# A change to a kernel

A Trainium2 kernel in Tile for eight cores. Each change is traced through the code before it is run; then its result is given, and at the end why.

## The inputs

From the reference program:

~~~python
D_MODEL = 1024
BATCH = 1
SEQ = 512
DEPTH = 2
GRID_W = 64
CTX_LEN = 256
HEAD_DIM = 64
ATT_HEADS = (D_MODEL // 2) // HEAD_DIM
ATT_KV_HEADS = ATT_HEADS // 4
ATT_GROUP = ATT_HEADS // ATT_KV_HEADS
ATT_WIDTH = ATT_HEADS * HEAD_DIM
KV_WIDTH = ATT_KV_HEADS * HEAD_DIM
WINDOW = 128
BLOCK = 128
ROPE_BASE = 10000.0
RWKV_HEADS = (D_MODEL // 2) // HEAD_DIM
RWKV_WIDTH = RWKV_HEADS * HEAD_DIM
DECAY_LORA = 64
ICLR_LORA = 64
GATE_LORA = 128
MLP_HIDDEN = 4 * D_MODEL
N_EVEN = (DEPTH + 1) // 2
N_ODD = DEPTH // 2
NORM_EPS = 1e-6
GN_EPS = 64e-5
ATT_SPLITS = (ATT_WIDTH, KV_WIDTH, KV_WIDTH)
RWKV_SPLITS = (RWKV_WIDTH, RWKV_WIDTH, RWKV_WIDTH, DECAY_LORA, DECAY_LORA, ICLR_LORA, ICLR_LORA, GATE_LORA)
ATT_IN_WIDTH = ATT_WIDTH + 2 * KV_WIDTH
RWKV_IN_WIDTH = 3 * RWKV_WIDTH + 2 * DECAY_LORA + 2 * ICLR_LORA + GATE_LORA
AB_IN_WIDTH = ATT_IN_WIDTH + RWKV_IN_WIDTH
MIX_WIDTH = ATT_WIDTH + RWKV_WIDTH
F32 = jnp.float32
~~~

The reference program's inputs, by name, type and shape, before any split over the cores:

~~~text
x: bfloat16 [1, 512, 1024]
c: bfloat16 [1, 1024]
ctx: bfloat16 [1, 256, 1024]
c_ctx: bfloat16 [1024]
mod_w: bfloat16 [2, 1024, 6144]
mod_b: bfloat16 [2, 6144]
norm_g: bfloat16 [2, 4, 1024]
mlp_w1: bfloat16 [2, 1024, 4096]
mlp_w2: bfloat16 [2, 4096, 1024]
ab_w_in: bfloat16 [1, 1024, 2688]
ab_w_out: bfloat16 [1, 1024, 1024]
att_sink: bfloat16 [1, 8]
rwkv_mu: bfloat16 [1, 1920]
rwkv_w0: bfloat16 [1, 2, 512]
rwkv_w2: bfloat16 [1, 2, 64, 512]
rwkv_a0: bfloat16 [1, 2, 512]
rwkv_a2: bfloat16 [1, 2, 64, 512]
rwkv_g2: bfloat16 [1, 128, 512]
rwkv_kk: bfloat16 [1, 512]
rwkv_ka: bfloat16 [1, 512]
rwkv_rk: bfloat16 [1, 8, 64]
rwkv_ln_w: bfloat16 [1, 512]
rwkv_ln_b: bfloat16 [1, 512]
conv_w_in: bfloat16 [1, 1024, 3072]
conv_w: bfloat16 [1, 3, 1024]
conv_w_out: bfloat16 [1, 1024, 1024]
~~~

## The kernel

This version passes the check below. Parts that the changes do not touch are left out, as marked.

~~~python
from contextlib import ExitStack
import numpy as np
import ml_dtypes
import concourse.bass as bass
import concourse.tile as tile
from concourse import mybir
from concourse.kernels.custom_comms import mesh
BF = mybir.dt.bfloat16
F32 = mybir.dt.float32
AF = mybir.ActivationFunctionType
OP = mybir.AluOpType
AX = mybir.AxisListType
G8 = [list(range(8))]
ALL = ("core_a", "core_b", "hbm")
EXPM05 = 0.6065306597126334
NCH = 12
SC0 = 256
def input_shard_spec():
    return {
        "mlp_w1": (None, None, ALL),
        "mlp_w2": (None, ALL, None),
        "rwkv_w0": (None, None, ALL),
# ... lines 23 to 39 left out
    ident = np.eye(128)
# ... lines 41 to 47 left out
    ones_d = np.full((128, 128), 1.0 / 1024)
# ... lines 49 to 51 left out
    cent2 = np.concatenate([cent, cent], 0)
    j64 = np.full((128, 64), 1.0 / 64)
# ... lines 54 to 82 left out
def kernel(tc, ins, outs, dbg=None):
    nc = tc.nc
    V, A, T, P, SP = nc.vector, nc.scalar, nc.tensor, nc.gpsimd, nc.sync
# ... lines 86 to 91 left out
    with ExitStack() as base:
        pp = base.enter_context(tc.psum_pool(name="ps", bufs=5))
        ppa = base.enter_context(tc.psum_pool(name="psa", bufs=1))
        pools = []
        def push(name):
            st = ExitStack()
            base.push(st)
            pools.append((st.enter_context(tc.sbuf_pool(name=name, bufs=1, reuse_waits="tile")), st))
        def pop():
            pools.pop()[1].close()
        cnt = [0]
        def ST(shape, dt, name, tag=None, at=-1):
            return pools[at][0].tile(shape, dt, name=name, tag=tag or name)
# ... lines 105 to 108 left out
        def bank(dt=F32):
            cnt[0] += 1
            return pp.tile([128, 512 if dt == F32 else 1024], dt, name=f"bk{cnt[0]}", tag="bk")
        def dump(name, ap):
            if dbg is not None and name in dbg:
                SP.dma_start(out=dbg[name], in_=ap)
# ... lines 115 to 118 left out
        C = lambda n: con[:, coff[n][0]:coff[n][1]]
# ... lines 120 to 127 left out
        for t_ in (PR1, PR2, W2B, A2B):
# ... lines 129 to 144 left out
        WLO = ST([128, 8, 384], BF, "WLO", at=1)
        WH = ST([128, 8, 6, 64], BF, "WH", at=1)
        modA = ST([128, 8, 256], BF, "modA")
        P.dma_start(out=PRc[0:8, :], in_=ins["c"].rearrange("o (k p) -> (o k) p", p=128))
        P.dma_start(out=PRc[8:16, :], in_=ins["c_ctx"].rearrange("(k p) -> k p", p=128))
        P.dma_start(out=con[:, 0:128], in_=c_dram[:, 0:128])
        SP.dma_start(out=x96[0:64, :], in_=ins["x"][0, bass.ds(pid * 64, 64), :])
        SP.dma_start(out=x96[64:96, :], in_=ins["ctx"][0, bass.ds(pid * 32, 32), :])
        A.dma_start(out=modA[:], in_=mw0[:, :, bass.ds(pida * 256, 256)])
        SP.dma_start(out=xh[0:1, :], in_=ins["x"][0, bass.ds((pid * 64 + 511) % 512, 1), :])
        SP.dma_start(out=xh[1:2, :], in_=ins["x"][0, bass.ds((pid * 64 + 64) % 512, 1), :])
        A.dma_start(out=xh[2:3, :], in_=ins["ctx"][0, bass.ds((pida * 32 + 255) % 256, 1), :])
        A.dma_start(out=xh[3:4, :], in_=ins["ctx"][0, bass.ds((pida * 32 + 32) % 256, 1), :])
        SP.dma_start(out=WLO[:], in_=wab[:, :, 2304:2688])
        P.dma_start(out=PR1[0:64, :], in_=ins["norm_g"].rearrange("l i (k p) -> (l i k) p", p=128))
        P.dma_start(out=PR1[64:112, :], in_=ins["mod_b"][0:1].rearrange("l (t p) -> (l t) p", p=128))
        SP.dma_start(out=hm[:], in_=h_dram[bass.ds(pid, 1), :].to_broadcast([128, 2]))
        mu = ins["rwkv_mu"]
        SP.dma_start(out=PR2[51:54, :], in_=mu[:, 1536:1920].rearrange("o (g c) -> (o g) c", g=3))
# ... lines 164 to 168 left out
        SP.dma_start(out=PR2[54:57, 64:128], in_=mug[:, bass.ds(pid * 64, 64)])
        SP.dma_start(out=PR2[0:48, :], in_=ins["mod_b"][1:2].rearrange("l (t p) -> (l t) p", p=128))
        SP.dma_start(out=PR2[48:51, :], in_=ins["conv_w"][0])
        r2 = lambda row: PR2[row:row + 1, :].rearrange("o (g c) -> o g c", g=2)
        SP.dma_start(out=r2(57), in_=ins["rwkv_w0"])
        SP.dma_start(out=r2(58), in_=ins["rwkv_a0"])
        b2 = lambda ap: ap.unsqueeze(1).to_broadcast([1, 2, 64])
        SP.dma_start(out=r2(59), in_=b2(ins["rwkv_kk"]))
        SP.dma_start(out=r2(60), in_=b2(ins["rwkv_ka"]))
        SP.dma_start(out=r2(61), in_=b2(ins["rwkv_rk"][0]))
        SP.dma_start(out=PR2[62:63, 64:128], in_=ins["rwkv_ln_w"])
        SP.dma_start(out=PR2[63:64, 64:128], in_=ins["rwkv_ln_b"])
# ... lines 181 to 189 left out
        WO = ST([128, 8, 1024], BF, "WO", at=0)
        W1 = [ST([128, 8, 512], BF, "W1_0", at=0), None]
        Wm2 = [ST([128, 4, 1024], BF, "Wm2_0", at=0), None]
        def order(ins_, *prev):
            for p_ in prev:
                tc.add_manual_dep(ins_.ins, p_.ins.name, mybir.DependencyInfo(mybir.DependencyClass.NoSync, mybir.DependencyReason.DATA),
                                  reason="issue order")
            return ins_
        def behind(dma, other):
            tc.add_manual_dep(dma.ins, other.ins.name, mybir.DependencyInfo(mybir.DependencyClass.Sync, mybir.DependencyReason.DATA),
                              reason="loads of later stages leave the DMA engines to the first exchanges")
        def loads2(ins_):
            for i in (0, 1):
                behind(SP.dma_start(out=WH[:, :, i, :], in_=wab[:, :, bass.ds(offs[i], 64)]), ins_)
            behind(SP.dma_start(out=con[:, 128:], in_=c_dram[:, 128:]), ins_)
            for i in (4, 5):
                behind(SP.dma_start(out=WH[:, :, i, :], in_=wab[:, :, bass.ds(offs[i], 64)]), ins_)
            behind(SP.dma_start(out=rope[:], in_=r_dram[:, :]), ins_)
            behind(SP.dma_start(out=G2[:], in_=ins["rwkv_g2"][0]), ins_)
            behind(SP.dma_start(out=sinkb[:], in_=ins["att_sink"].to_broadcast([128, 1])), ins_)
        def loads3(ins_):
            behind(SP.dma_start(out=modB0[:], in_=mw0[:, :, bass.ds(pid * 512 + 2048, 512)]), ins_)
            behind(SP.dma_start(out=modB1[:], in_=mw1[:, :, bass.ds(pid * 768, 768)]), ins_)
            wo_v = ins["ab_w_out"][0].rearrange("(h r p) d -> h p r d", h=2, p=64)
            for h in range(2):
                behind(SP.dma_start(out=WO[h * 64:h * 64 + 64], in_=wo_v[h]), ins_)
            behind(SP.dma_start(out=W1[0][:], in_=ins["mlp_w1"][0].rearrange("(k p) n -> p k n", p=128)), ins_)
            behind(SP.dma_start(out=Wm2[0][:], in_=ins["mlp_w2"][0].rearrange("(k p) n -> p k n", p=128)), ins_)
        ident = C("ident")
        epsc = ST([128, 4], F32, "epsc", at=0)
# ... lines 220 to 222 left out
        FULL, LO, HI = slice(0, 128), slice(0, 64), slice(64, 128)
        D2 = ((0, LO), (1, HI))
        pb = bank(BF)
# ... lines 226 to 281 left out
        def colize(PR, name):
            pb = bank(BF)
            T.transpose(pb[:, 0:128], PR[:], ident)
            t = ST([128, 128], F32, name, at=0)
            V.tensor_copy(t[:], pb[:, 0:128])
            return t
# ... lines 288 to 295 left out
        for c, src, sl in ((0, msgL[0], slice(1, 65)), (0, msgL[1], slice(1, 65)), (1, msgC, slice(67, 99)),
# ... lines 297 to 300 left out
            E = V
# ... lines 302 to 341 left out
        last_mm = []
        def proj(i, ctx=True):
            pl = bank()
            pc = bank() if ctx else None
            for k in range(8):
                mm_ = T.matmul(pl[:], WH[:, k, i:i + 2, :], hT[:, k, 256:768], start=(k == 0), stop=(k == 7))
                if k == 0:
                    order(mm_, lmm)
                if ctx:
                    mm_ = T.matmul(pc[:, 0:256], WH[:, k, i:i + 2, :], hT[:, k, 0:256], start=(k == 0), stop=(k == 7))
            last_mm.append(mm_)
            return pl, pc
        def mix(E, dst, buf, mi, lo, hi):
            prm = ST([128, 770], BF, f"prm{mi}", tag=f"prm{mi}")
            tmp = ST([128, 770], BF, f"tmp{mi}", tag=f"tmp{mi}")
            E.tensor_scalar(prm[HI, lo:hi], buf[HI, lo + 1:hi + 1], mus[HI, 0, mi:mi + 1], None, OP.mult)
            E.tensor_tensor(tmp[HI, lo:hi], buf[HI, lo:hi], buf[HI, lo + 2:hi + 2], OP.add)
            E.tensor_scalar(tmp[HI, lo:hi], tmp[HI, lo:hi], mus[HI, 1, mi:mi + 1], None, OP.mult)
            E.tensor_tensor(dst[:, -512:], tmp[HI, 258:770], prm[HI, 258:770], OP.add)
            if lo == 0:
                E.tensor_tensor(dst[:, 0:256], tmp[HI, 0:256], prm[HI, 0:256], OP.add)
        QK = ST([128, 512], BF, "QK")
        KA = ST([64, 768], BF, "KA")
        RD = ST([128, 512], BF, "RD")
        KD = ST([128, 768], BF, "KD")
        VM = ST([128, 768], BF, "VM")
# ... lines 368 to 390 left out
        sq = ST([128, 768], BF, "sqk")
# ... lines 392 to 411 left out
        A.activation(e3[LO], inc[LO], AF.Exp, scale=EXPM05)
        A.activation(e3[HI], exc[HI], AF.Exp, scale=-EXPM05)
        A.activation(e2[LO], exc[LO], AF.Exp, scale=-EXPM05)
        A.activation(e2[HI], inc[HI], AF.Exp, scale=EXPM05)
# ... lines 416 to 444 left out
        AR = ST([128, 12, 2, 64], BF, "AR")
# ... lines 446 to 460 left out
        xl = ST([128, 512], F32, "xl", at=0)
        pb = bank(BF)
# ... lines 463 to 465 left out
        dg = ST([128, 3, 128], BF, "dg", at=0)
        for i in range(3):
            V.tensor_scalar(dg[:, i, :], ident, pcol(48 + i), None, OP.mult)
        XW = ST([128, 12, 128], BF, "XW")
        BT = ST([128, 12, 64], BF, "BT")
        KT = ST([128, 12, 64], BF, "KT")
        VT = ST([128, 12, 64], BF, "VT")
        def tposes(src, dst, sc=1.0):
            pb = bank(BF)
            for n in range(12):
                for d, s in D2:
                    i_, id_ = src(n, s)
                    T.transpose(pb[s, n * 64:n * 64 + 64], i_, id_)
            A.activation(dst, w3(pb[:, 0:768]), AF.Copy, scale=sc)
# ... lines 480 to 490 left out
        GR = ((0, 4), (4, 8), (8, 12))
# ... lines 492 to 552 left out
        for (a, b) in GR:
            p1 = bank()
            for n in range(a, b):
                for d, s in D2:
                    T.matmul(p1[s, (n - a) * 64:(n - a) * 64 + 64], AkT[s, n, :], VT[s, n, :], start=True, stop=True)
            A.activation(XW[:, a:b, 64:128], v4(p1, b - a, 64), AF.Copy)
        level(2)
        level(3)
        level(4)
        UF = uu[1]
        WU = ST([128, 12, 128], BF, "WU")
        for g in range(3):
            p1 = bank()
            for j in range(4):
                n = g * 4 + j
                for d, s in D2:
                    T.matmul(p1[s, j * 128:j * 128 + 128], UF[s, n, :], XW[s, n, :], start=True, stop=True)
            if g != 1:
                A.activation(WU[:, g * 4:g * 4 + 4, :], v4(p1, 4, 128), AF.Copy)
            else:
                V.tensor_copy(WU[:, g * 4:g * 4 + 4, :], v4(p1, 4, 128))
        GT = ST([128, 12, 64], BF, "GT")
        NT = ST([128, 12, 64], F32, "NT")
        step_of = {n: i for i, n in enumerate(ob)}
        for (a, b) in GR:
            p1 = bank()
            for n in range(a, b):
                for d, s in D2:
                    T.matmul(p1[s, (n - a) * 64:(n - a) * 64 + 64], WU[s, n, 0:64], BT[s, n, :], start=True, stop=False)
                    T.matmul(p1[s, (n - a) * 64:(n - a) * 64 + 64], ident[s, s], ident[s, s], start=False, stop=True)
            A.activation(GT[:, a:b, :], v4(p1, b - a, 64), AF.Copy)
        for (a, b) in GR:
            p1 = bank()
            for i in range(a, b):
                for d, s in D2:
                    n = i if d == 0 else ob[i]
                    sl = slice((i - a) * 64, (i - a) * 64 + 64)
                    T.matmul(p1[s, sl], BT[s, n, :], WU[s, n, 64:128], start=True, stop=False)
                    T.matmul(p1[s, sl], KT[s, n, :], VT[s, n, :], start=False, stop=True)
            V.tensor_tensor(NT[:, a:b, :], v4(p1, b - a, 64),
                            Dst[:, a:b].unsqueeze(2).to_broadcast([128, b - a, 64]), OP.mult)
        Q = ST([128, 8, 64], BF, "Q")
        p1 = bank()
        for j in range(8):
            for d, s in D2:
                T.matmul(p1[s, j * 64:j * 64 + 64], WU[s, 4 + j, 0:64], RbT[s, j, :], start=True, stop=False)
                T.matmul(p1[s, j * 64:j * 64 + 64], ident[s, s], AR[s, 4 + j, 1, :], start=False, stop=True)
        A.activation(Q[:], v4(p1, 8, 64), AF.Copy)
        MB = [ST([128, 48], F32, f"MB{l}", at=0) for l in range(2)]
# ... lines 602 to 619 left out
        SS = ST([128, 12, 64], BF, "SS")
        mixT = ST([128, 512], BF, "mixT", at=0)
        VA = ST([128, 6, 64], BF, "VA")
        QR = ST([64, 512], BF, "QR")
# ... lines 624 to 626 left out
        def rope_part():
            pw = ppa.tile([128, 512], F32, name="pw", tag="tp")
            T.matmul(pw[:], C("perm"), QK[:], start=True, stop=True)
            t1 = ST([128, 512], BF, "t1")
            t2 = ST([128, 512], BF, "t2")
            P.tensor_tensor(t1[:], QK[:], rope[:, 0:512], OP.mult)
            V.tensor_tensor(t2[:], pw[:], rope[:, 512:1024], OP.mult)
            P.tensor_tensor(QR[:], t1[LO, :], t2[LO, :], OP.add)
            P.tensor_tensor(KA[:, 256:768], t1[HI, :], t2[HI, :], OP.add)
            V.tensor_copy(sinkf[:], sinkb[:])
            V.tensor_scalar(nsink[:], sinkb[:], -1.0, None, OP.mult)
            pb = ppa.tile([128, 1024], BF, name="pva", tag="tp")
            for j in range(6):
                o = 1 + j * 128 if j < 2 else 259 + (j - 2) * 128
                T.transpose(pb[:, j * 64:j * 64 + 64], bufv[LO, o:o + 128], ident[LO, LO])
            A.activation(VA[:], pb[:, 0:384].rearrange("p (n c) -> p n c", c=64), AF.Copy)
        def segs_of(b):
            return [0, 1] + [2 + j for j in range(max(0, b - 1), min(3, b + 1) + 1)]
        def att1(b):
            segs = segs_of(b)
            sc = ppa.tile([128, 1024], F32, name=f"sc{b}", tag="sc")
            q = QR[:, b * 128:(b + 1) * 128]
            T.matmul(sc[:, 0:256], q, KA[:, 0:256], start=True, stop=True)
            for bk in range(2):
                sg_ = [x for x in range(2, len(segs)) if x // 4 == bk]
# ... lines 652 to 655 left out
                mk = [x for x in sg_ if segs[x] - 2 != b]
                T.matmul(sc[:, c0:c1], q, KA[:, k0:k0 + c1 - c0], start=True, stop=not mk)
                for x in mk:
                    m_ = C("mprev") if segs[x] - 2 < b else C("mnext")
                    T.matmul(sc[:, x * 128:(x + 1) * 128], ident, m_, start=False, stop=(x == mk[-1]))
            mx = ST([128, 4], F32, f"mx{b}")
            w = 128 * len(segs)
            order(V.tensor_reduce(mx[:, 0:1], sc[:, 0:w], AX.X, OP.max), ar_)
            V.tensor_scalar(mx[:, 1:2], mx[:, 0:1], -0.125, nsink[:], OP.mult, OP.min)
            att[b] = (sc, mx, w, segs)
        def att2(b):
            sc, mx, w, segs = att[b]
            pt = ST([128, 640], BF, f"pt{b}", tag=f"pt{b % 2}")
            A.activation(pt[:, 0:w], sc[:, 0:w], AF.Exp, scale=0.125, bias=mx[:, 1:2], accum_out=mx[:, 2:3])
            A.activation(mx[:, 3:4], sinkf[:], AF.Exp, bias=mx[:, 1:2])
            att[b] = (pt, mx, w, segs)
        def att3(b):
            pt, mx, w, segs = att[b]
            V.tensor_tensor(mx[:, 2:3], mx[:, 2:3], mx[:, 3:4], OP.add)
            V.reciprocal(mx[:, 3:4], mx[:, 2:3])
            V.tensor_scalar(pt[:, 0:w], pt[:, 0:w], mx[:, 3:4], None, OP.mult)
            pb = ppa.tile([128, 1024], BF, name=f"ptp{b}", tag="tp")
            for x in range(len(segs)):
                T.transpose(pb[:, x * 128:(x + 1) * 128], pt[:, x * 128:(x + 1) * 128], ident)
            ptT = ST([128, 640], BF, f"ptT{b}", tag=f"ptT{b % 2}")
            A.activation(ptT[:, 0:w], pb[:, 0:w], AF.Copy)
            att[b] = (ptT, segs)
        def att4(b):
            ptT, segs = att[b]
            po = ppa.tile([128, 512], F32, name=f"po{b}", tag="tp")
            for x, sgm in enumerate(segs):
                T.matmul(po[LO, 0:128], VA[:, sgm, :], ptT[:, x * 128:(x + 1) * 128], start=(x == 0), stop=(x == len(segs) - 1))
            A.activation(mixT[LO, b * 128:(b + 1) * 128], po[LO, 0:128], AF.Copy)
        glw = ST([128, 512], F32, "glw")
        bvg = ST([128, 512], F32, "bvg")
        rk_ = ST([128, 512], BF, "rk_")
        gate = ST([128, 512], F32, "gate")
        def gate1():
            sgg = lg[:, :, 2, 0:64]
            pg = bank()
            T.matmul(pg[HI, :], G2[:], sgg, start=True, stop=True)
            A.activation(gate[HI, :], pg[HI, :], AF.Copy)
            A.activation(glw[HI, :], pg[HI, :], AF.Copy, scale=pr2[HI, 62:63])
            P.tensor_tensor(rk_[:], kdir[:, 256:768], RD[:], OP.mult)
        def gate2():
            rkb = ST([128, 64], BF, "rkb")
            V.tensor_copy(rkb[:], pcol(61).to_broadcast([128, 64]))
            pbn = bank()
            T.matmul(pbn[HI, :], rkb[:], rk_[:], start=True, stop=True)
            A.activation(bvg[HI, :], pbn[HI, :], AF.Copy)
            P.tensor_tensor(bvg[HI, :], bvg[HI, :], VM[HI, 256:768], OP.mult)
            P.tensor_scalar(bvg[HI, :], bvg[HI, :], pr2[HI, 63:64], None, OP.add)
            P.tensor_tensor(bvg[HI, :], bvg[HI, :], gate[HI, :], OP.mult)
        side = [rope_part, lambda: att1(0), lambda: (att2(0), gate1()), lambda: (att3(0), att1(1)), lambda: (att2(1), att4(0)),
                lambda: (att3(1), att1(2)), lambda: (att2(2), att4(1), gate2()), lambda: (att3(2), att1(3)),
                lambda: (att2(3), att4(2)), lambda: att3(3), lambda: att4(3)]
        V.tensor_copy(SS[:, 1, :], NT[:, 0, :])
        py = bank()
        def emit_py(st):
            for d, s in D2:
                n = st if d == 0 else ob[st]
                j = n - 4
                sl = slice(j * 64, j * 64 + 64)
                T.matmul(py[s, sl], WU[s, n, 64:128], RbT[s, j, :], start=True, stop=False)
                T.matmul(py[s, sl], VT[s, n, :], RkT[s, j, :], start=False, stop=False)
                T.matmul(py[s, sl], SS[s, st, :], Q[s, j, :], start=False, stop=True)
        side[0]()
        for i in range(1, 11):
            p1 = bank()
            for d, s in D2:
                n = i if d == 0 else ob[i]
                T.matmul(p1[s, 0:64], GT[s, n, :], SS[s, i, :], start=True, stop=True)
            V.scalar_tensor_tensor(SS[:, i + 1, :], p1[:, 0:64], Dst[:, i:i + 1], NT[:, i, :], OP.mult, OP.add)
            side[i]()
            if i >= 3:
                emit_py(i + 1)
        Y = ST([128, 512], BF, "Y")
        ysq = ST([128, 512], BF, "ysq")
        lv = ST([128, 512], F32, "lv")
        yn = ST([128, 512], F32, "yn")
        pyc, pv_ = bank(), bank()
        H2 = (slice(0, 256), slice(256, 512))
        for h in H2:
            A.activation(Y[:, h], py[:, h], AF.Copy)
            T.matmul(pyc[HI, h], C("cent2"), Y[:, h], start=True, stop=True)
        for h in H2:
            A.activation(ysq[HI, h], pyc[HI, h], AF.Square)
            T.matmul(pv_[HI, h], C("j64")[HI, :], ysq[HI, h], start=True, stop=True)
            V.tensor_tensor(yn[HI, h], pyc[HI, h], glw[HI, h], OP.mult)
        for h in H2:
            A.activation(lv[HI, h], pv_[HI, h], AF.Ln, bias=epsc[HI, 1:2])
            A.activation(lv[HI, h], lv[HI, h], AF.Exp, scale=-0.5)
            V.tensor_tensor(yn[HI, h], yn[HI, h], lv[HI, h], OP.mult)
            V.tensor_tensor(mixT[HI, h], yn[HI, h], bvg[HI, h], OP.add)
        dump("mixT", mixT[:])
        pop()
        pop()
        push("p2")
        CW = ST([128, 8, 3, 128], BF, "CW")
        cwv = ins["conv_w_in"][0].rearrange("(k p) (g c) -> p k g c", p=128, g=3)
        for g in range(3):
            SP.dma_start(out=CW[:, :, g, :], in_=cwv[:, :, g, bass.ds(pid * 128, 128)])
        CO = ST([128, 8, 1024], BF, "CO")
        SP.dma_start(out=CO[:], in_=ins["conv_w_out"][0].rearrange("(r p) d -> p r d", p=128))
        W1[1] = ST([128, 8, 512], BF, "W1_1")
        Wm2[1] = ST([128, 4, 1024], BF, "Wm2_1")
        SP.dma_start(out=W1[1][:], in_=ins["mlp_w1"][1].rearrange("(k p) n -> p k n", p=128))
        SP.dma_start(out=Wm2[1][:], in_=ins["mlp_w2"][1].rearrange("(k p) n -> p k n", p=128))
        cu = ST([128, 514], BF, "cu")
        V.memset(cu[:, 0:1], 0.0)
        V.memset(cu[:, 513:514], 0.0)
        kb = lambda v, n=8: v.unsqueeze(2).to_broadcast([128, n, 64])
        tb = lambda v, n=8: v.unsqueeze(1).to_broadcast([128, n, 64])
        k3 = lambda t: t.rearrange("p (k t) -> p k t", t=64)
        HK = (slice(0, 256), slice(256, 512))
        GS = (gvec["sm", 0], gvec["sa", 1], gvec["sm", 1])
        GV = (gvec["ga", 0], gvec["gm", 0], gvec["ga", 1], gvec["gm", 1])
        SH = (mv(0, 3), mv(1, 0), mv(1, 3))
        gvgs, shb = [], []
        for i in range(3):
            t = ST([128, 8], F32, f"gvgs{i}")
            V.tensor_tensor(t[:], GV[i][:], GS[i][:], OP.mult)
            gvgs.append(t)
            t = ST([128, 8], BF, f"shb{i}")
            V.tensor_copy(t[:], SH[i])
            shb.append(t)
        def send(pieces, **kw):
            with tc.collective(replica_groups=G8, shared_outs=[o for o, _ in pieces], sems=len(pieces)) as cc:
                for (o, i_), sem in zip(pieces, cc.sems):
                    cc.remote_dma_broadcast_einops(o, i_, remote_sem=sem, **kw)
                for (o, i_), sem in zip(pieces, cc.sems):
                    cc.wait_inc(sem, 16, acquire=[o])
        xlg = ST([128, 512], F32, "xlg")
        V.tensor_tensor(k3(xlg[:]), k3(xl[:]), kb(GS[0][:]), OP.mult)
        kh = lambda t, hf: t.rearrange("p (k h t) -> p k h t", k=8, h=2)[:, :, hf, :]
        k8 = lambda t: t.rearrange("p (k t) -> p k t", t=32)
        kb32 = lambda v: v.unsqueeze(2).to_broadcast([128, 8, 32])
        tb32 = lambda v: v.unsqueeze(1).to_broadcast([128, 8, 32])
        hag = [ST([128, 8, 256], BF, f"hag{i}") for i in range(2)]
        r2g = [ST([128, 8, 32], F32, f"r2g{i}") for i in range(2)]
        hbg = [ST([128, 8, 256], BF, f"hbg{i}") for i in range(2)]
        r2h = [ST([128, 8, 32], F32, f"r2h{i}") for i in range(2)]
        pin = tc.keep_in_program_order
        MM = lambda *a, **k: pin(T.matmul(*a, **k))
        def warm(n):
            p_ = bank()
            for _ in range(n):
                MM(p_[:, 0:256], ident, con[:, 0:256], start=True, stop=True)
        def biases(lhs, n, i):
            pb_ = bank()
            for j in range(n):
                for k in range(8):
                    MM(pb_[:, j:j + 1], lhs(k, j), shb[i][:, k:k + 1], start=(k == 0), stop=(k == 7))
            t = ST([128, n], F32, f"bias{i}")
            V.tensor_copy(t[:], pb_[:, 0:n])
            return t
        def renorm(i):
            def half(hf, y, r1, gather):
                ygs = ST([128, 8, 32], F32, f"ygs{i}_{hf}", tag=f"t_ygs{hf}")
                yg = ST([128, 8, 32], F32, f"yg{i}_{hf}", tag=f"t_yg{hf}")
                u = ST([128, 8, 32], BF, f"u{i}_{hf}", tag=f"t_u{hf}")
                at = []
                def first():
                    V.tensor_tensor(ygs[:], y, kb32(gvgs[i][:]), OP.mult)
                    V.tensor_tensor(yg[:], y, kb32(GV[i][:]), OP.mult)
                    V.tensor_tensor(ygs[:], ygs[:], tb32(r1[:]), OP.mult)
                    at.append(V.tensor_tensor(u[:], ygs[:], kh(xlg[:], hf), OP.add))
                    gather(2 * hf, u[:].rearrange("p k t -> p (k t)"))
                def second():
                    order(V.tensor_tensor(yg[:], yg[:], tb32(r1[:]), OP.mult), at[0])
                    V.tensor_tensor(kh(xl[:], hf), kh(xl[:], hf), yg[:], OP.add)
                    r2 = rms_half(kh(xl[:], hf), f"x{i}_{hf}")
                    gather(2 * hf + 1, r2[:])
                return first, second
            return half
        def rms_half(src, name):
            s_ = ST([128, 8, 32], BF, f"sq_{name}", tag="t_sqh" + name[0] + name[-1])
            A.activation(s_[:], src, AF.Square)
            p_ = bank() if name[0] == "y" else ppa.tile([128, 512], F32, name=f"rp_{name}", tag="tp")
            for k in range(8):
                MM(p_[:, 0:32], C("ones_d"), s_[:, k, :], start=(k == 0), stop=(k == 7))
            l_ = ST([128, 32], F32, f"ln_{name}", tag="t_lnh" + name[0] + name[-1])
            A.activation(l_[:], p_[:, 0:32], AF.Ln, bias=epsc[:, 0:1])
            r_ = ST([128, 32], F32, f"rs_{name}", tag="t_rsh" + name[0] + name[-1])
            A.activation(r_[:], l_[:], AF.Exp, scale=-0.5)
            return r_
        def a2a_small(src, name):
            rc = ST([128, 8, 64], BF, f"rc_{name}", tag="t_rc")
            send([(rc[:], src[:].rearrange("p (s t) -> p s t", s=8))], rearrange="R P S F -> S P R F")
            return rc
        def outproj(rc, W, i, between):
            y = [t_[:, 0:256].rearrange("p (k t) -> p k t", t=32)
                 for t_ in (ppa.tile([128, 1024], F32, name=f"ypo{i}", tag="sc"), bank())]
            outs_ = [hag[0][:], r2g[0][:], hag[1][:], r2g[1][:]]
            def proj_(hf, ms):
                for m in ms:
                    for r in range(8):
                        MM(y[hf][:, m, :], W[:, r, m * 128:(m + 1) * 128], rc[:, r, hf * 32:hf * 32 + 32], start=(r == 0), stop=(r == 7))
            with tc.collective(replica_groups=G8, shared_outs=outs_, sems=4) as cc:
                def gather(n, src):
                    cc.remote_dma_broadcast_einops(outs_[n], src, remote_sem=cc.sems[n], repeat="R p f -> S p R f")
                    cc.wait_inc(cc.sems[n], 16, acquire=[outs_[n]])
                proj_(0, range(8))
                proj_(1, range(5))
                r1 = rms_half(y[0], f"y{i}o_0")
                proj_(1, range(5, 8))
                first, then = renorm(i)(0, y[0], r1, gather)
                first()
                r1 = rms_half(y[1], f"y{i}o_1")
                then()
                warm(6)
                first, then = renorm(i)(1, y[1], r1, gather)
                first()
                between()
                then()
            if i < 2:
                V.tensor_tensor(k3(xlg[:]), k3(xl[:]), kb(GS[i + 1][:]), OP.mult)
        bcv = []
        def mlp(l, r2, b1, after_fold, between, after_last, more, start):
            acts = [ST([128, 4, 256], BF, f"ac{l}_{h}", tag=f"ac{h}") for h in range(2)]
            def w1(hf, j2):
                p_ = bank()
                for q in range(2):
                    j = 2 * j2 + q
                    for k in range(8):
                        MM(p_[:, q * 256:q * 256 + 256], W1[l][:, k, j * 128:(j + 1) * 128], hag[hf][:, :, k * 32:k * 32 + 32],
                                 start=(k == 0), stop=(k == 7))
                z_ = ST([128, 2, 256], BF, f"z{l}_{hf}{j2}", tag=f"z{j2}")
                v_ = lambda t: t.rearrange("p q (r t) -> p q r t", t=32)
                pin(V.tensor_tensor(v_(z_[:]), p_[:].rearrange("p (q r t) -> p q r t", q=2, t=32),
                                r2[hf][:].unsqueeze(1).to_broadcast([128, 2, 8, 32]), OP.mult))
                r_ = ST([128, 2, 256], BF, f"rl{l}_{hf}{j2}", tag=f"rl{j2}")
                for q in range(2):
                    pin(V.tensor_scalar(r_[:, q], z_[:, q], b1[:, 2 * j2 + q:2 * j2 + q + 1], 0.0, OP.add, OP.max))
                pin(V.tensor_tensor(acts[hf][:, 2 * j2:2 * j2 + 2, :], r_[:], r_[:], OP.mult))
            PC = ((0, 0, 8), (1, 0, 4), (1, 4, 6), (1, 6, 8))
            NP = len(PC)
            parts = [ST([128, 8, b - a, 32], BF, f"part{l}_{i}", tag=f"part{i}") for i, (_, a, b) in enumerate(PC)]
            rcv = [ST([128, 8, (b - a) * 32], BF, f"rcv{l}_{i}", tag=f"rcv{i}") for i, (_, a, b) in enumerate(PC)]
            yps = [ppa.tile([128, 1024], F32, name=f"yps{l}", tag="sc")]
            y = lambda hf: yps[hf][:, 0:256].rearrange("p (k t) -> p k t", t=32)
            def w2(items, mid=None):
                ps = [bank() for _ in items]
                for j2 in range(2):
                    for n, (p_, (i, m)) in enumerate(zip(ps, items)):
                        hf, a, _ = PC[i]
                        for q, j in ((0, 0), (0, 1)) if j2 == 0 else ((0, 2), (0, 3), (1, 0), (1, 1), (1, 2), (1, 3)):
                            MM(p_[:, q * 256:q * 256 + 256], Wm2[l][:, j, (m + q) * 128:(m + q + 1) * 128], acts[hf][:, j, :],
                               start=(j == 0), stop=(j == 3))
                        if j2 == 0:
                            continue
                        dst = parts[i][:, :, m - a:m - a + 2, :].rearrange("p s m t -> p m s t")
                        src = p_[:].rearrange("p (m s t) -> p m s t", m=2, s=8)
                        if m == 6:
                            A.activation(dst[:, 0], src[:, 0], AF.Copy)
                            pin(V.tensor_copy(dst[:, 1], src[:, 1]))
                        else:
                            A.activation(dst, src, AF.Copy)
                        if m + 2 == PC[i][2]:
                            ship(i)
                        if mid and n == 1:
                            mid[1]()
                    if mid and j2 == 0:
                        mid[0]()
            def fold(i):
                hf, a, b = PC[i]
                for r in range(8):
                    MM(yps[hf][:, a * 32:b * 32], ident, rcv[i][:, r, :], start=(r == 0), stop=(r == 7))
            start(lambda: w1(0, 0))
            with tc.collective(replica_groups=G8, shared_outs=[r_[:] for r_ in rcv] + more, sems=NP + len(more)) as cc:
                def ship(i):
                    cc.remote_dma_broadcast_einops(rcv[i][:], parts[i][:].rearrange("p s k t -> p s (k t)"), remote_sem=cc.sems[i],
                                                   rearrange="R P S F -> S P R F")
                    cc.wait_inc(cc.sems[i], 16, acquire=[rcv[i][:]])
                def gather(n, src):
                    cc.remote_dma_broadcast_einops(more[n], src, remote_sem=cc.sems[NP + n], repeat="R p f -> S p R f")
                    cc.wait_inc(cc.sems[NP + n], 16, acquire=[more[n]])
                w1(0, 1)
                w1(1, 0)
                w2([(0, 0), (0, 2), (0, 4), (0, 6)])
                w1(1, 1)
                r1 = []
                w2([(1, 0), (1, 2), (2, 4)], (lambda: fold(0), lambda: r1.append(rms_half(y(0), f"y{l}m_0"))))
                w2([(3, 6)])
                if l == 0:
                    bcv.append(biases(lambda k, j: CW[:, k, j, :], 3, 1))
                else:
                    warm(4)
                first, second = after_fold(0, y(0), r1[0], gather)
                first()
                second()
                yps.append(bank())
                for i in range(1, NP):
                    fold(i)
                r1 = rms_half(y(1), f"y{l}m_1")
                first, second = after_fold(1, y(1), r1, gather)
                first()
                between()
                second()
            after_last()
        rc = a2a_small(mixT, "mix")
        b1_0 = biases(lambda k, j: W1[0][:, k, j * 128:(j + 1) * 128], 4, 0)
        warm(10)
        dump("xl1", xl[:])
        G_ = (1, 2, 0)
        zt = [ST([128, 512], F32, f"cz{j}") for j in range(3)]
        th = lambda t, hf: t.rearrange("p (r h t) -> p h r t", h=2, t=32)[:, hf]
        def conv_in(hf, js):
            for j in js:
                o_ = bank()[:, 0:256]
                for k in range(8):
                    MM(o_, CW[:, k, G_[j], :], hbg[hf][:, :, k * 32:k * 32 + 32], start=(k == 0), stop=(k == 7))
                t = th(zt[j][:], hf)
                V.tensor_tensor(t, o_.rearrange("p (r t) -> p r t", t=32), r2h[hf][:], OP.mult)
                if j == 1:
                    A.activation(t, t, AF.Identity, bias=bcv[0][:, 2:3])
                    V.scalar_tensor_tensor(th(cu[:, 1:513], hf), th(zt[0][:], hf), bcv[0][:, 1:2], t, OP.add, OP.mult)
        mlp(0, r2g, b1_0, renorm(1),
            lambda: conv_in(0, (0, 1)),
            lambda: conv_in(0, (2,)),
            [hbg[0][:], r2h[0][:], hbg[1][:], r2h[1][:]],
            lambda w: outproj(rc, WO, 0, w))
        dump("xl2", xl[:])
        conv_in(1, (0, 1, 2))
        V.tensor_tensor(k3(xlg[:]), k3(xl[:]), kb(GS[2][:]), OP.mult)
        pcv = bank()
        for i in range(3):
            MM(pcv[:], dg[:, i, :], cu[:, i:i + 512], start=(i == 0), stop=(i == 2))
        cy = ST([128, 512], BF, "cy")
        V.scalar_tensor_tensor(cy[:], zt[2][:], bcv[0][:, 0:1], pcv[:], OP.add, OP.mult)
        rc = a2a_small(cy, "cv")
        b1_1 = biases(lambda k, j: W1[1][:, k, j * 128:(j + 1) * 128], 4, 2)
        warm(8)
        dump("xl3", xl[:])
        fin = [ST([128, 8, 256], BF, f"fin{i}") for i in range(2)]
        ov = out.rearrange("o (r h t) (g f) -> h (t g) (o r) f", r=8, h=2, g=4)
        def to_out(hf, y, r1, gather):
            yg = ST([128, 8, 32], F32, f"ygf{hf}")
            xb = ST([128, 2, 32, 4], BF, f"xb{hf}")
            xo = ST([128, 256], BF, f"xo{hf}")
            kq = lambda v: v.rearrange("p (g q) t -> p q t g", q=2)
            def first():
                V.tensor_tensor(yg[:], y, kb32(GV[3][:]), OP.mult)
                V.tensor_tensor(yg[:], yg[:], tb32(r1[:]), OP.mult)
                for q in range(2):
                    V.tensor_tensor(xb[:, q], kq(yg[:])[:, q], kq(kh(xl[:], hf))[:, q], OP.add)
            def second():
                pb = ppa.tile([128, 1024], BF, name=f"pbo{hf}", tag="tp")
                for q in range(2):
                    T.transpose(pb[:, q * 128:q * 128 + 128], xb[:, q].rearrange("p t g -> p (t g)"), ident)
                A.activation(xo[:], pb[:, 0:256], AF.Copy)
                gather(hf, xo[:])
                for e, E in enumerate((SP, A)):
                    E.dma_start(out=ov[hf][:, 4 * e:4 * e + 4, :], in_=fin[hf][:, 4 * e:4 * e + 4, :])
            return first, second
        mlp(1, r2g, b1_1, to_out, lambda: None, lambda: None, [f_[:] for f_ in fin],
            lambda w: outproj(rc, CO, 2, w))
~~~

## The check

Each version is built for the chip and then run in the instruction-level simulator with its race detector on. The run must end, and the outputs must be finite and agree with the reference within bounds. A version can fail by a data race, a semaphore race, a deadlock, NaN or inf, wrong values, a read of memory that it has not written, or a refusal by the build. The simulator fills memory that was never written with NaN and refuses most reads of bytes that still belong to an earlier tile. Tile gives a tile its slot at its first write; tiles of one tag take their slots in the order in which the code first writes them, while other ready work may be reordered; a deadlock over slots is found when the kernel is built.

## Change 1, to the kernel above

~~~diff
--- before.py
+++ after.py
@@ -685,7 +685,10 @@
             po = ppa.tile([128, 512], F32, name=f"po{b}", tag="tp")
             for x, sgm in enumerate(segs):
                 T.matmul(po[LO, 0:128], VA[:, sgm, :], ptT[:, x * 128:(x + 1) * 128], start=(x == 0), stop=(x == len(segs) - 1))
-            A.activation(mixT[LO, b * 128:(b + 1) * 128], po[LO, 0:128], AF.Copy)
+            for q in range(2):
+                o_ = q * 256 + b * 64
+                A.activation(mixT[LO, o_:o_ + 64].rearrange("p (r t) -> p r t", t=32),
+                             po[LO, 0:128].rearrange("p (r h t) -> p h r t", h=2, t=32)[:, q], AF.Copy)
         glw = ST([128, 512], F32, "glw")
         bvg = ST([128, 512], F32, "bvg")
         rk_ = ST([128, 512], BF, "rk_")
@@ -733,20 +736,22 @@
         ysq = ST([128, 512], BF, "ysq")
         lv = ST([128, 512], F32, "lv")
         yn = ST([128, 512], F32, "yn")
-        pyc, pv_ = bank(), bank()
+        pyc, pv_ = [bank(), bank()], [bank(), bank()]
         H2 = (slice(0, 256), slice(256, 512))
-        for h in H2:
-            A.activation(Y[:, h], py[:, h], AF.Copy)
-            T.matmul(pyc[HI, h], C("cent2"), Y[:, h], start=True, stop=True)
-        for h in H2:
-            A.activation(ysq[HI, h], pyc[HI, h], AF.Square)
-            T.matmul(pv_[HI, h], C("j64")[HI, :], ysq[HI, h], start=True, stop=True)
-            V.tensor_tensor(yn[HI, h], pyc[HI, h], glw[HI, h], OP.mult)
-        for h in H2:
-            A.activation(lv[HI, h], pv_[HI, h], AF.Ln, bias=epsc[HI, 1:2])
+        rt = lambda t: t.rearrange("p (r t) -> p r t", t=32)
+        hv = lambda t, h: t.rearrange("p (r h t) -> p h r t", h=2, t=32)[:, h]
+        for i, h in enumerate(H2):
+            A.activation(rt(Y[:, h]), hv(py[:], i), AF.Copy)
+            T.matmul(pyc[i][HI, 0:256], C("cent2"), Y[:, h], start=True, stop=True)
+        for i, h in enumerate(H2):
+            A.activation(ysq[HI, h], pyc[i][HI, 0:256], AF.Square)
+            T.matmul(pv_[i][HI, 0:256], C("j64")[HI, :], ysq[HI, h], start=True, stop=True)
+            V.tensor_tensor(rt(yn[HI, h]), rt(pyc[i][HI, 0:256]), hv(glw[HI, :], i), OP.mult)
+        for i, h in enumerate(H2):
+            A.activation(lv[HI, h], pv_[i][HI, 0:256], AF.Ln, bias=epsc[HI, 1:2])
             A.activation(lv[HI, h], lv[HI, h], AF.Exp, scale=-0.5)
             V.tensor_tensor(yn[HI, h], yn[HI, h], lv[HI, h], OP.mult)
-            V.tensor_tensor(mixT[HI, h], yn[HI, h], bvg[HI, h], OP.add)
+            V.tensor_tensor(rt(mixT[HI, h]), rt(yn[HI, h]), hv(bvg[HI, :], i), OP.add)
         dump("mixT", mixT[:])
         pop()
         pop()
@@ -839,9 +844,9 @@
             r_ = ST([128, 32], F32, f"rs_{name}", tag="t_rsh" + name[0] + name[-1])
             A.activation(r_[:], l_[:], AF.Exp, scale=-0.5)
             return r_
-        def a2a_small(src, name):
-            rc = ST([128, 8, 64], BF, f"rc_{name}", tag="t_rc")
-            send([(rc[:], src[:].rearrange("p (s t) -> p s t", s=8))], rearrange="R P S F -> S P R F")
+        def a2a_small(srcs, name):
+            rc = [ST([128, 8, 32], BF, f"rc_{name}{hf}", tag=f"t_rc{hf}") for hf in range(2)]
+            send([(r_[:], s_) for r_, s_ in zip(rc, srcs)], rearrange="R P S F -> S P R F")
             return rc
         def outproj(rc, W, i, between):
             y = [t_[:, 0:256].rearrange("p (k t) -> p k t", t=32)
@@ -850,7 +855,7 @@
             def proj_(hf, ms):
                 for m in ms:
                     for r in range(8):
-                        MM(y[hf][:, m, :], W[:, r, m * 128:(m + 1) * 128], rc[:, r, hf * 32:hf * 32 + 32], start=(r == 0), stop=(r == 7))
+                        MM(y[hf][:, m, :], W[:, r, m * 128:(m + 1) * 128], rc[hf][:, r, :], start=(r == 0), stop=(r == 7))
             with tc.collective(replica_groups=G8, shared_outs=outs_, sems=4) as cc:
                 def gather(n, src):
                     cc.remote_dma_broadcast_einops(outs_[n], src, remote_sem=cc.sems[n], repeat="R p f -> S p R f")
@@ -862,6 +867,7 @@
                 first, then = renorm(i)(0, y[0], r1, gather)
                 first()
                 r1 = rms_half(y[1], f"y{i}o_1")
+                warm(9)
                 then()
                 warm(6)
                 first, then = renorm(i)(1, y[1], r1, gather)
@@ -871,7 +877,7 @@
             if i < 2:
                 V.tensor_tensor(k3(xlg[:]), k3(xl[:]), kb(GS[i + 1][:]), OP.mult)
         bcv = []
-        def mlp(l, r2, b1, after_fold, between, after_last, more, start):
+        def mlp(l, r2, b1, after_fold, between, after_last, more, start, extra=lambda hf: None):
             acts = [ST([128, 4, 256], BF, f"ac{l}_{h}", tag=f"ac{h}") for h in range(2)]
             def w1(hf, j2):
                 p_ = bank()
@@ -932,28 +938,34 @@
                     cc.wait_inc(cc.sems[NP + n], 16, acquire=[more[n]])
                 w1(0, 1)
                 w1(1, 0)
+                extra(0)
                 w2([(0, 0), (0, 2), (0, 4), (0, 6)])
                 w1(1, 1)
-                r1 = []
-                w2([(1, 0), (1, 2), (2, 4)], (lambda: fold(0), lambda: r1.append(rms_half(y(0), f"y{l}m_0"))))
+                extra(1)
+                half0 = []
+                def head0():
+                    h_ = after_fold(0, y(0), gather)
+                    half0.append(h_[1])
+                    h_[0]()
+                w2([(1, 0), (1, 2), (2, 4)], (lambda: fold(0), head0))
                 w2([(3, 6)])
                 if l == 0:
                     bcv.append(biases(lambda k, j: CW[:, k, j, :], 3, 1))
                 else:
                     warm(4)
-                first, second = after_fold(0, y(0), r1[0], gather)
-                first()
-                second()
+                for t_ in half0[0]:
+                    t_()
                 yps.append(bank())
                 for i in range(1, NP):
                     fold(i)
-                r1 = rms_half(y(1), f"y{l}m_1")
-                first, second = after_fold(1, y(1), r1, gather)
-                first()
+                head, tails = after_fold(1, y(1), gather)
+                head()
+                tails[0]()
                 between()
-                second()
+                for t_ in tails[1:]:
+                    t_()
             after_last()
-        rc = a2a_small(mixT, "mix")
+        rc = a2a_small([mixT[:, hf * 256:hf * 256 + 256].rearrange("p (r t) -> p r t", t=32) for hf in range(2)], "mix")
         b1_0 = biases(lambda k, j: W1[0][:, k, j * 128:(j + 1) * 128], 4, 0)
         warm(10)
         dump("xl1", xl[:])
@@ -967,10 +979,17 @@
                     MM(o_, CW[:, k, G_[j], :], hbg[hf][:, :, k * 32:k * 32 + 32], start=(k == 0), stop=(k == 7))
                 t = th(zt[j][:], hf)
                 V.tensor_tensor(t, o_.rearrange("p (r t) -> p r t", t=32), r2h[hf][:], OP.mult)
+                if j == 0:
+                    A.activation(t, t, AF.Identity, bias=bcv[0][:, 1:2])
                 if j == 1:
-                    A.activation(t, t, AF.Identity, bias=bcv[0][:, 2:3])
-                    V.scalar_tensor_tensor(th(cu[:, 1:513], hf), th(zt[0][:], hf), bcv[0][:, 1:2], t, OP.add, OP.mult)
-        mlp(0, r2g, b1_0, renorm(1),
+                    V.scalar_tensor_tensor(th(cu[:, 1:513], hf), t, bcv[0][:, 2:3], th(zt[0][:], hf), OP.add, OP.mult)
+        def renorm_half(hf, y, gather):
+            r1, tails = [], []
+            def head():
+                r1.append(rms_half(y, f"y0m_{hf}"))
+                tails.extend(renorm(1)(hf, y, r1[0], gather))
+            return head, tails
+        mlp(0, r2g, b1_0, renorm_half,
             lambda: conv_in(0, (0, 1)),
             lambda: conv_in(0, (2,)),
             [hbg[0][:], r2h[0][:], hbg[1][:], r2h[1][:]],
@@ -978,35 +997,61 @@
         dump("xl2", xl[:])
         conv_in(1, (0, 1, 2))
         V.tensor_tensor(k3(xlg[:]), k3(xl[:]), kb(GS[2][:]), OP.mult)
-        pcv = bank()
-        for i in range(3):
-            MM(pcv[:], dg[:, i, :], cu[:, i:i + 512], start=(i == 0), stop=(i == 2))
-        cy = ST([128, 512], BF, "cy")
-        V.scalar_tensor_tensor(cy[:], zt[2][:], bcv[0][:, 0:1], pcv[:], OP.add, OP.mult)
-        rc = a2a_small(cy, "cv")
+        cys = []
+        for hf in range(2):
+            pcv = bank()
+            for i in range(3):
+                rhs = cu[:, i:i + 512].rearrange("p (r h t) -> p h r t", h=2, t=32)[:, hf]
+                MM(pcv[:, 0:256], dg[:, i, :], rhs, start=(i == 0), stop=(i == 2))
+            cy = ST([128, 8, 32], BF, f"cy{hf}")
+            V.scalar_tensor_tensor(cy[:], th(zt[2][:], hf), bcv[0][:, 0:1], pcv[:, 0:256].rearrange("p (r t) -> p r t", t=32),
+                                   OP.add, OP.mult)
+            cys.append(cy[:])
+        rc = a2a_small(cys, "cv")
         b1_1 = biases(lambda k, j: W1[1][:, k, j * 128:(j + 1) * 128], 4, 2)
         warm(8)
         dump("xl3", xl[:])
         fin = [ST([128, 8, 256], BF, f"fin{i}") for i in range(2)]
         ov = out.rearrange("o (r h t) (g f) -> h (t g) (o r) f", r=8, h=2, g=4)
-        def to_out(hf, y, r1, gather):
-            yg = ST([128, 8, 32], F32, f"ygf{hf}")
-            xb = ST([128, 2, 32, 4], BF, f"xb{hf}")
+        ones1 = ST([128, 1], BF, "ones1")
+        V.memset(ones1[:], 1.0 / 1024)
+        xT = [ST([128, 256], F32, f"xT{i}") for i in range(2)]
+        kq = lambda v: v.rearrange("p (g q) t -> p q t g", q=2)
+        def x_tokens(hf):
+            if True:
+                hi = ST([128, 2, 32, 4], BF, f"xhi{hf}")
+                lo = ST([128, 2, 32, 4], BF, f"xlo{hf}")
+                P.tensor_copy(hi[:], kq(kh(xl[:], hf)))
+                P.tensor_tensor(lo[:], kq(kh(xl[:], hf)), hi[:], OP.subtract)
+                p_ = ppa.tile([128, 512], F32, name=f"pxt{hf}", tag="tp")
+                for q in range(2):
+                    for n, part in enumerate((hi, lo)):
+                        MM(p_[:, q * 128:q * 128 + 128], part[:, q].rearrange("p t g -> p (t g)"), ident, start=(n == 0), stop=(n == 1))
+                A.activation(xT[hf][:], p_[:, 0:256], AF.Copy)
+        def out_half(hf, y, gather):
+            sq = ST([128, 8, 32], BF, f"sqf{hf}")
+            yg = ST([128, 2, 32, 4], BF, f"ygf{hf}")
             xo = ST([128, 256], BF, f"xo{hf}")
-            kq = lambda v: v.rearrange("p (g q) t -> p q t g", q=2)
-            def first():
-                V.tensor_tensor(yg[:], y, kb32(GV[3][:]), OP.mult)
-                V.tensor_tensor(yg[:], yg[:], tb32(r1[:]), OP.mult)
+            r1 = ST([128, 2], F32, f"r1f{hf}")
+            pr, pt = bank(), bank()
+            def head():
+                A.activation(sq[:], y, AF.Square)
+                for k in range(8):
+                    MM(pr[:, 0:1], sq[:, k, :].unsqueeze(2).to_broadcast([128, 32, 4]), ones1[:], start=(k == 0), stop=(k == 7))
+                A.activation(r1[:, 0:1], pr[:, 0:1], AF.Ln, bias=epsc[:, 0:1])
+                A.activation(r1[:, 1:2], r1[:, 0:1], AF.Exp, scale=-0.5)
+                V.tensor_tensor(yg[:], kq(y), GV[3][:].rearrange("p (g q) -> p q g", q=2).unsqueeze(2).to_broadcast([128, 2, 32, 4]), OP.mult)
+            def tail():
                 for q in range(2):
-                    V.tensor_tensor(xb[:, q], kq(yg[:])[:, q], kq(kh(xl[:], hf))[:, q], OP.add)
-            def second():
-                pb = ppa.tile([128, 1024], BF, name=f"pbo{hf}", tag="tp")
-                for q in range(2):
-                    T.transpose(pb[:, q * 128:q * 128 + 128], xb[:, q].rearrange("p t g -> p (t g)"), ident)
-                A.activation(xo[:], pb[:, 0:256], AF.Copy)
-                gather(hf, xo[:])
+                    MM(pt[:, q * 128:q * 128 + 128], yg[:, q].rearrange("p t g -> p (t g)"), ident, start=True, stop=True)
+                V.scalar_tensor_tensor(xo[:], pt[:, 0:256], r1[:, 1:2], xT[hf][:], OP.mult, OP.add)
                 for e, E in enumerate((SP, A)):
-                    E.dma_start(out=ov[hf][:, 4 * e:4 * e + 4, :], in_=fin[hf][:, 4 * e:4 * e + 4, :])
-            return first, second
-        mlp(1, r2g, b1_1, to_out, lambda: None, lambda: None, [f_[:] for f_ in fin],
-            lambda w: outproj(rc, CO, 2, w))
+                    gather(2 * hf + e, xo[D2[e][1], :])
+                for e, E in enumerate((SP, A)):
+                    E.dma_start(out=ov[hf][D2[e][1]], in_=fin[hf][D2[e][1]])
+            return head, tail
+        def to_out(hf, y, gather):
+            head, tail = out_half(hf, y, gather)
+            return head, [tail]
+        mlp(1, r2g, b1_1, to_out, lambda: None, lambda: None, [f_[s_] for f_ in fin for _, s_ in D2],
+            lambda w: outproj(rc, CO, 2, w), x_tokens)
~~~

### Trace

1. The hunks in order.
 - att4: the one copy of `po` into `mixT[LO, ...]` becomes two, at columns `q*256 + b*64`, length 64.
 - Group norm tail: `pyc` and `pv_` become two banks each; Y, ysq, lv, yn and `mixT` go to half-major column order.
 - `a2a_small`: two receive tiles [128,8,32], tags `t_rc0` and `t_rc1`, two semaphores.
 - outproj: reads `rc[hf][:, r, :]`; `warm(9)` is added.
 - mlp: new `extra`, and head/tails in place of first/second.
 - conv_in: the bias of j=0 moves to ScalarE.
 - Conv: `pcv` and `cy` per half.
 - Output: `x_tokens`, `out_half`, four gathers with partition slices, `ov`/`fin` sliced by partition.

2. att4 columns. Token t = b*128 + r*64 + h*32 + t'. For b=0, q=0: destination 0:64 holds r=0,1 of h=0; q=1: 256:320. For b=3: 192:256 and 448:512. Half-major order is h*256 + R*32 + t' with R = 2b + r, so h*256 + b*64 + r*32 + t'. They agree. The source view [64, 2, 32] after `[:, q]` matches the destination [64, 2, 32]. The four b values cover all 512 columns once.

3. Group norm. `hv(py[:], i)` is [128, 8, 32] with step 64; `rt(Y[:, h])` is [128, 8, 32]. Y half i is thus half-major. `pyc[i][HI, 0:256]` takes a 256-column matmul in one bank with start=True. Square reads it into `ysq[HI, h]`; yn multiplies by `hv(glw[HI, :], i)`, and glw is token-major, so the view picks the same tokens. `bvg` likewise. `mixT[HI, h]` is half-major, like LO. `hv` receives `glw[HI, :]`, an AP of 64 partitions; its "p" is unconstrained. Both inputs of each SBUF-SBUF op begin at partition 64.

4. Banks there: is a pool of `bufs=5` enough for py plus two pyc plus two pv_? They are exactly five. A tile takes a slot at its first write. Before them, py is live and p1, pg and pbn are released at their last reads. First writes come in order: pyc0, pyc1, pv_0, pv_1. The five slots hold py, pyc0, pyc1, pv_0, pv_1, so nothing waits for something behind it. The list order of tile() calls is pyc0, pyc1, pv0, pv1, and the first writes agree.

5. PSUM banks in all: pp 5 banks; ppa `tp` 1 bank (512 F32, or 1024 BF) and `sc` [128,1024] F32 = 4 KiB = 2 banks; 8 in total. The change adds no ppa tag.

6. a2a_small. Source `mixT[:, hf*256:+256]` as "p (r t)" gives [128, 8, 32], with r as destination core; previously s = token block of 64. The core's own 64 tokens are R*64..: halves h=0 and h=1 of R. `rc[hf][:, r, :]` is then source rank r's 32 tokens of half hf, the same as the former `rc[:, r, hf*32:+32]`. `send` unpacks `(o, i_)` and uses sems=2: each waits 16. For "cv", `cys` holds `cy[:]` of [128, 8, 32]. The tag `t_rc0` is reused by "cv": its first writer is remote. The old `t_rc` tile had the same reuse, with a collective declared by `shared_outs`; each of the two is declared too. Between the reads of the first rc and the second send lie the exchanges of mlp, in which each core's pieces depend on outproj having read rc.

7. outproj. `warm(9)` is a bank tile with matmuls; `y[1]` is a bank still live. Live pp banks there: y[1] first written in `proj_(1, range(5))`; `rms_half(y[1], "y..o_1")` bank; warm; then the w1-less rest. `start` is called with outproj, whose `between` is w1(0,0). At most y[1], an rms bank, warm banks: below five, and each warm bank has no reader, so it is released after its last write.

8. mlp order: the closures `half0`, `h_`. `mid[0]()` is `fold(0)`, called at j2 == 0; `mid[1]()` is `head0`, called for n == 1 at j2 == 1. In l=0, `head0` calls `renorm_half(0, y(0), gather)`, which returns (head, tails), appends `h_[1]`, the list object, then calls head, which fills that list. `half0[0]` is the same list, then [first, second]. Good. For hf=1: `head()`, `tails[0]()`, `between()`, then `tails[1:]`; same order as before. `renorm(1)(hf, y, r1[0], gather)`: `renorm(i)` returns `half(hf, y, r1, gather)`, matching. The name `y0m_0` is the former `y{l}m_0`, first letter "y", so `bank()`.

9. In `w2` for `[(1,0),(1,2),(2,4)]`, three banks `ps` are open across j2=0, then at j2=1 `head0` runs after n=1 while ps[2] awaits its second half. For l=1, head0 creates out_half(0): `pr, pt = bank(), bank()`. pr is first written in head; pt in tail, after `w2([(3,6)])` and `warm(4)`. Does code order of tiles by tile() call matter? Slots go at first write, so pt takes its slot in tail. Live at pr's first write: ps0, ps1, ps2, pr = 4, with ps0 and ps1 already copied or about to be. No cycle: the copies of ps depend on their matmuls and on nothing behind them. Then w2 takes one bank, warm one, then pt. Before, the l=1 rms bank was in the same spot.

10. Is y(0) read in time? For l=1, `yps[0]` is the `sc` tile; `fold(0)` writes columns 0:256, start per call on 256 columns (8 matmuls, r accumulation in one region). head reads Square and `V.tensor_tensor(yg, kq(y), ...)`, once. kq(y): y is [128, 8, 32] "p (k t)" → "p (g q) t -> p q t g" gives [128, 2, 32, 4]. GV[3] [128, 8] as "p (g q) -> p q g" → [128, 2, 4], unsqueeze(2) → [128, 2, 1, 4], broadcast to [128, 2, 32, 4]. Good. Only one tensor input is in PSUM.

11. head's reduction: lhsT is `sq[:, k, :].unsqueeze(2).to_broadcast([128, 32, 4])`, 128 stationary columns in order (t g). rhs is ones1 [128, 1]. Output pr[128, 1]: partition t*4+g gets sum over p of sq[p, k, t]/1024. Summed over k, this is the mean square of token t: (t g) order as in yg and xo. A step-0 stationary operand is within the column-step range the Trainium skill gives for the fast weight load. 1/1024 is exact in bf16. ones1 is written by `V.memset` before use. The group's start flag clears bits in its own bank only.

12. r1[:, 0:1] = Ln(mean + eps), with `epsc[:, 0:1]` on 128 partitions; r1[:, 1:2] = Exp(-0.5·). It is a per-partition scalar, since partitions are now tokens × g.

13. tail: `MM(pt[:, q*128:+128], yg[:, q] as [128, 128], ident)` yields yg transposed: pt[(t g), q*128 + p]. pt is F32, bank(F32) 512 wide. Two start=True matmuls on disjoint columns in one bank: the second clears bits of the first, data stays, and nothing accumulates later. xo = pt*r1 + xT, with pt the only PSUM tensor and r1 fp32 pointer from SBUF. Output bf16 to SBUF.
 - yg is rounded to bf16 before the sum; the old xb was the bf16 sum, and yg is a smaller term, so precision is comparable.

14. x_tokens: hi in bf16, lo = x − hi in bf16; P reads SBUF only. `kq(kh(xl, hf))`: [128, 2, 32, 4]. Consecutive Pool instructions use the same partitions, and Tile adds semaphores. p_ accumulates hi (n=0, start) then lo for q=0; then q=1's start clears bits after q=0's group is complete. Fine. xT ACT copies 256 columns.
 - Is xl final when `x_tokens(0)` runs? It is called by `extra(0)` after `w1(1,0)` in mlp l=1; outproj i=2 has updated both halves of xl in `second`, in `start`. In l=1 the old to_out also added xl unscaled, and renorm(1) is not applied in l=1. outproj(…, 2, …) renorm(2) updates xl through GV[2]. Correct.
 - ppa tag `tp`: in mlp l=1, pxt0 and pxt1 are first written; earlier `tp` tiles are the rp_x2 ones, read by Ln. `y(0)` uses `sc`. No later `tp` tile exists. Does pxt0 wait on rp_x2_1? That is earlier in code and in PE pinned order, read by ACT: closes.

15. Pinned order on PE: with MM pinned, does PE ever wait for something behind itself? `x_tokens(0)` stands before w2 of half 0: it waits for xl of half 0, whose producers are V ops. V ops pinned: w1's z_, r_, acts. xl half updates (`then()`) are emitted before, not pinned. P.tensor_copy waits for V's xl update; that waits for y, r1, ready. No cycle. rms of the `second` uses MM as well and came earlier.

16. Partition slices in gathers: `more` = [fin0[LO], fin0[HI], fin1[LO], fin1[HI]], `f_[s_]` indexing a tile [128, 8, 256] by slice(0,64) gives [64, 8, 256]. Index `2*hf + e` with `xo[D2[e][1], :]` [64, 256] and "R p f -> S p R f". sems = NP + 4 = 8 for l=1; l=0 already has 4 + 4 = 8. The wait is 16 per semaphore.
 - Does a broadcast of 64 partitions still raise the semaphore to 16? The Trainium skill has a DMA's full count as 16 whatever the split. No other piece in the printed code has 64 partitions; the helper's per-destination accounting is not printed. It is the one new call form.

17. Output: `ov` is "h (t g) (o r) f": `ov[hf]` is [128, 8, 256]; `ov[hf][D2[e][1]]` is partitions 0:64 or 64:128 with [64, 8, 256]. fin[hf][LO] is the same shape. Rows (t g) match xo's partitions t*4+g; f = 256 columns: channel = g*256 + q*128 + p with k = 2g+q, xo column q*128+p. Correct. SP reads LO after gather e=0's acquire; A reads HI after e=1's. `wait_inc` acquires only the matching slice, so each DMA depends on its own. Each output byte is written once.
 - `out.rearrange` merges "(t g)": t step 1024 elements, g step 256, which merge; "o r" with o=1. As before.

18. conv_in: j=0: zt[0] half gets + bcv[:, 1:2] by Identity; j=1: (t + bcv[:, 2:3]) * zt[0]. Formerly (zt0 + b1)*(zt1 + b2). Equal. `bcv` is filled before conv_in(0) in `between`. The ScalarE in-place is as formerly for j=1. Types unchanged.

19. Conv per half: `cu[:, i:i+512]` viewed as [128, 8, 32] with step 64, moving operand 256 columns. Half h tokens need neighbours at r*64+h*32−1+…; `cu` is written for both halves by conv_in(1) earlier, and columns 0, 513 by memset. `pcv[:, 0:256]` matches dims [128, 256] against rhs [128, 8, 32]; w1 already has such a form. Two pcv banks. `th(zt[2], hf)` [128, 8, 32], PSUM in1 viewed the same. cy half-major, sent as in step 6.

20. SBUF growth. Removed: cy 1024 B, ygf 2×1024, xb 2×512, xo 2×512, rc 1024 B. Added: cy 2×512, rc 2×512, xhi/xlo 4×512 = 2048, xT 2×1024, sqf 2×512, ygf 2×512, xo 2×512, ones1 and r1 small. Net about +3 KiB in p2, with padding. The whole total cannot be formed with lines left out; p2 replaces the two popped pools.

21. Weighing. Values, shapes, slots and orders close in steps 2 to 19. The riskiest new access is the 64-partition gather into `fin[hf]` with its own semaphore, closed by `cc.wait_inc(cc.sems[NP + n], 16, acquire=[more[n]])` and the matching `fin[hf][D2[e][1]]` read. Remaining doubts are the unseen SBUF total and the helper's handling of half-partition pieces. The forecast is that the version passes.

Verdict before the run: it passes the check (chance of passing: 77 in 100).

### Result

The version was refused by the build.

~~~text
AssertionError: matmul: the stationary operand (lhsT) lowers to [[256, 128], [1, 32], [0, 4]], which must be a [K, M] pattern with exactly one free dimension (got 3 dims including the partition dim); slice or rearrange lhsT so its free dims merge (the compiler back end: "RHS AP can only have one free dimension")
~~~

## Trying a fix

The message refuses a stationary operand that lowers to `[[256, 128], [1, 32], [0, 4]]`. In `out_half`, `sq` is `[128, 8, 32]`, hence 256 elements a partition; `sq[:, k, :].unsqueeze(2).to_broadcast([128, 32, 4])` adds 32 tokens at step 1 and four repeats at step 0. Steps 1 and 0 cannot merge, so two free dimensions remain where lhsT may have one. Step 11 checked order and count, but not this form. A repair can supply 128 adjacent columns in (t g) order. The repeats can be made where Square writes `sq`, since an activation input may carry a broadcast; the reduction then still yields one value per (t g) partition. The other new stationary operands, `part[:, q]` and `yg[:, q]`, are stored contiguously and merge; the stepped view of `cu` is a moving operand.

~~~diff
--- before.py
+++ after.py
@@ -1030,5 +1030,5 @@
                 A.activation(xT[hf][:], p_[:, 0:256], AF.Copy)
         def out_half(hf, y, gather):
-            sq = ST([128, 8, 32], BF, f"sqf{hf}")
+            sq = ST([128, 8, 32, 4], BF, f"sqf{hf}", tag="sqf")
             yg = ST([128, 2, 32, 4], BF, f"ygf{hf}")
             xo = ST([128, 256], BF, f"xo{hf}")
@@ -1036,7 +1036,7 @@
             pr, pt = bank(), bank()
             def head():
-                A.activation(sq[:], y, AF.Square)
+                A.activation(sq[:], y.unsqueeze(3).to_broadcast([128, 8, 32, 4]), AF.Square)
                 for k in range(8):
-                    MM(pr[:, 0:1], sq[:, k, :].unsqueeze(2).to_broadcast([128, 32, 4]), ones1[:], start=(k == 0), stop=(k == 7))
+                    MM(pr[:, 0:1], sq[:, k].rearrange("p t g -> p (t g)"), ones1[:], start=(k == 0), stop=(k == 7))
                 A.activation(r1[:, 0:1], pr[:, 0:1], AF.Ln, bias=epsc[:, 0:1])
                 A.activation(r1[:, 1:2], r1[:, 0:1], AF.Exp, scale=-0.5)
~~~

Each `sq[:, k]` now merges to 128 elements at step 1, and the sums keep their values and order. The shared tag `sqf` takes 2 KiB a partition instead of two tiles of 512 bytes, so 1 KiB more; the second Square waits only for matmuls already ahead in the pinned order. The build stopped early, so the unseen SBUF total, the 64-partition gathers and the three-free-dimension vector operands remain untested. A pass is more likely than not. Chance of passing: 76 in 100.

The patched version passed the check.

The run confirms the edited reduction, the 64-partition gathers, the vector operands with three free dimensions and the SBUF total for the check; the patched version was not run on a chip. The patch cures the fault and keeps the whole change. The shared tag `sqf` is there for space and not for the fault. The wait that it gives the second half's Square, for the first half's reduction matmuls, adds no new order: that Square reads `y(1)`, whose fold matmuls stand behind those reductions in the pinned order of the PE. No run tested separate tiles.

## Why change 1 failed

The deciding rule is the build's, and the message states it: lhsT must be [K, M] with exactly one free dimension. Before the change the mean square came from `rms_half`, where `C("ones_d")` is the stationary operand and `s_[:, k, :]` moves, each one contiguous run. The change swapped the roles, so the repeat over g fell in the stationary slot.

On a chip. The build refuses this version, so no program exists and nothing reaches a chip.

The trace in hindsight. Step 11 went wrong. It worked out the order "(t g)" of the operand and closed legality with "A step-0 stationary operand is within the column-step range the Trainium skill gives for the fast weight load." That range (-1,023 to 1,024) concerns one column step, and no single step describes this operand. The number of free dims was never counted. Other printed stationary operands, such as `WH[:, k, i:i + 2, :]` (128 contiguous) and `CW[:, k, G_[j], :]`, each reduce to one run.

Step 21 therefore ranked the 64-partition gather as the riskiest access and missed this one; the patched version passed with those gathers unchanged. Step 16 rests the count of 16 on the wrong rule: the skill's 16 is the full count of one DMA's completion semaphore, while the 16 declared here is made up by eight senders, each adding 2 to every receiver's semaphore in a broadcast with `repeat=`.

Step 15's list of pinned V ops leaves out `pin(V.tensor_copy(dst[:, 1], src[:, 1]))` in `w2`; that copy waits for matmuls that stand before it, so the step's conclusion is unchanged. Step 19 has `conv_in(1)` write both halves of `cu`; it writes half 1 alone, and half 0 comes from `conv_in(0, (0, 1))`, which is also earlier, so the step's conclusion stands.

To carry over. When a change puts a broadcast or rearranged view in the stationary slot of a matmul, write its step and count pairs and check that the free dims merge into one; an inner step-0 repeat after a step-1 run does not.
